# A change to a kernel

A Trainium2 kernel in Tile for eight cores. Each change is traced through the code before it is run; then its result is given, and at the end why.

## The inputs

From the reference program:

~~~python
D_MODEL = 2048
BATCH = 1
SEQ = 512
DEPTH = 1
CHUNK = 64
LEFT_CHUNKS = 8
BAND = LEFT_CHUNKS + 1
N_HEADS = 16
HEAD_DIM = 64
ATTN_WIDTH = N_HEADS * HEAD_DIM
MAX_REL = 128
POOL_WINDOWS = (2, 4, 8, 16)
N_POOL_GROUPS = len(POOL_WINDOWS)
POOL_WIDTH = D_MODEL // 2
POOL_GROUP = POOL_WIDTH // N_POOL_GROUPS
IN_WIDTH = 3 * ATTN_WIDTH + POOL_WIDTH + 2 * D_MODEL
D_FF = ((8 * D_MODEL + 3 * 256 - 1) // (3 * 256)) * 256
EPS = 1e-6
NEG_INF = -1e30
kernel_name = "hybrid_chunk_attn_pool_gated_block"
_drawn_inputs = setup_float32
def setup_float32(seed: int = 0) -> dict:
    key = jax.random.key(0)
    ks = jax.random.split(key, 16)
    f32 = jnp.float32
    def nrm(k, shape, fan_in):
        return jax.random.normal(k, shape, f32) * (fan_in ** -0.5)
    def gain(k, shape):
        return 1.0 + 0.02 * jax.random.normal(k, shape, f32)
    return {
        "x": jax.random.normal(ks[0], (BATCH, SEQ, D_MODEL), f32),
        "norm_mix": gain(ks[1], (DEPTH, D_MODEL)),
        "w_in": nrm(ks[2], (DEPTH, D_MODEL, IN_WIDTH), D_MODEL),
        "rel_bias": 0.1 * jax.random.normal(ks[3], (DEPTH, N_HEADS, 2 * MAX_REL + 1), f32),
        "pool_w": nrm(ks[4], (DEPTH, N_POOL_GROUPS, POOL_GROUP, POOL_GROUP), POOL_GROUP),
        "pool_scale": gain(ks[5], (DEPTH, POOL_WIDTH)),
        "w_branch_a": nrm(ks[6], (DEPTH, ATTN_WIDTH, D_MODEL), ATTN_WIDTH),
        "w_branch_b": nrm(ks[7], (DEPTH, POOL_WIDTH, D_MODEL), POOL_WIDTH),
        "w_out": nrm(ks[8], (DEPTH, D_MODEL, D_MODEL), D_MODEL),
        "norm_ffn": gain(ks[9], (DEPTH, D_MODEL)),
        "w_gate_up": nrm(ks[10], (DEPTH, D_MODEL, 2 * D_FF), D_MODEL),
        "w_down": nrm(ks[11], (DEPTH, D_FF, D_MODEL), D_FF),
        "norm_final": gain(ks[12], (D_MODEL,)),
    }
def setup_float32(seed=0):
    import zlib
    import numpy as np
    out = dict(_drawn_inputs(seed))
    spreads = {}
    factors = {'norm_mix': 5.199,
     'rel_bias': 8.0,
     'pool_scale': 5.705,
     'norm_ffn': 14.193,
     'norm_final': 8.448}
    for name, (base, spread) in spreads.items():
        noise = np.random.default_rng([zlib.crc32(name.encode()), seed]).standard_normal(out[name].shape)
        drawn = base * np.exp(spread * noise) if base else spread * noise
        out[name] = __import__('jax').numpy.asarray(drawn.astype(out[name].dtype))
    for name, factor in factors.items():
        out[name] = (out[name] * factor).astype(out[name].dtype)
    return out
def setup_inputs():
    return {k: jnp.asarray(v).astype(jnp.bfloat16) for k, v in setup_float32(0).items()}
~~~

## The kernel

This version passes the check below.

~~~python
import math
from contextlib import ExitStack
import ml_dtypes
import numpy as np
import concourse.bass as bass
import concourse.tile as tile
from concourse import mybir
BF = mybir.dt.bfloat16
F32 = mybir.dt.float32
ACT = mybir.ActivationFunctionType
ALU = mybir.AluOpType
AX = mybir.AxisListType
ALL = ("core_a", "core_b", "hbm")
GROUPS = [list(range(8))]
D = 2048
S = 512
FF = 5632
FFC = 704
EPS = 1e-6
def input_shard_spec():
    return {
        "w_branch_a": (None, None, ALL),
        "w_branch_b": (None, None, ALL),
        "w_out": (None, None, ALL),
        "w_down": (None, None, ALL),
    }
def _consts():
    ident = np.eye(128)
    cb = np.concatenate([ident, np.fliplr(ident), 2.0 * ident, np.ones((128, 256))], axis=1).astype(ml_dtypes.bfloat16)
    cf = np.eye(128, dtype=np.float32)
    band = np.zeros((4, 128, 3, 128), np.float32)
    for g, w in enumerate((2, 4, 8, 16)):
        for t in range(128):
            n = min(t + 1, w)
            for s in range(max(0, t + 1 - w), t + 1):
                band[g, s, 0, t] += 1.0 / n
                band[g, s, 1, t] += 1.0 / w
            band[g, t, 0, t] -= 1.0
            band[g, t, 1, t] -= 1.0
            for s in range(t + 1 - w, 0):
                band[g, 128 + s, 2, t] += 1.0 / w
    return cb, cf, band.reshape(4 * 128, 384).astype(ml_dtypes.bfloat16)
def kernel(tc, ins, outs):
    nc = tc.nc
    cb_np, cf_np, band_np = _consts()
    cb_d = nc.inline_tensor(cb_np, name="c_bf")
    cf_d = nc.inline_tensor(cf_np, name="c_f32")
    band_d = nc.inline_tensor(band_np, name="c_band")
    x = ins["x"][0]
    w_in = ins["w_in"][0]
    rb = ins["rel_bias"][0]
    out = outs[0][0]
    pid = nc.partition_id(engines=[mybir.EngineType.SP])
    pida = nc.scalar.partition_id()
    es = ExitStack()
    with es:
        cp = es.enter_context(tc.sbuf_pool(name="cp", bufs=1))
        wp = es.enter_context(tc.sbuf_pool(name="wp", bufs=1))
        rp = es.enter_context(tc.sbuf_pool(name="rp", bufs=1))
        sp = es.enter_context(tc.sbuf_pool(name="sp", bufs=2))
        ps = es.enter_context(tc.psum_pool(name="ps", bufs=1))
        def mm_ps(nm="mm"):
            return ps.tile([128, 512], F32, tag="mm", bufs=6, name=nm)
        def tr_ps(nm="tr"):
            return ps.tile([128, 1024], BF, tag="tr", bufs=2, name=nm)
        cb = cp.tile([128, 640], BF, name="cb")
        identf_t = cp.tile([128, 128], F32, name="cf")
        identf = identf_t[:]
        ident = cb[:, 0:128]
        anti = cb[:, 128:256]
        ident2 = cb[:, 256:384]
        ones = cb[:, 384:640]
        wa = wp.tile([128, 8, 256], BF, name="wa")
        wc = wp.tile([128, 8, 256], BF, name="wc")
        wo = wp.tile([128, 16, 256], BF, name="wo")
        wgu = wp.tile([128, 16, 2 * FFC], BF, name="wgu")
        mall = [rp.tile([128, 8, 512], BF, name=f"mall{h}") for h in range(2)]
        xall = [rp.tile([128, 8, 516], BF, name=f"xall{h}") for h in range(2)]
        yall = xall
        ypay = [rp.tile([128, 512], BF, name=f"ypay{h}") for h in range(2)]
        mpay = [rp.tile([128, 512], BF, name=f"mpay{h}") for h in range(2)]
        xpay = [rp.tile([128, 516], BF, name=f"xpay{h}") for h in range(2)]
        Rb = cp.tile([128, 512], F32, name="Rb")
        R2b = cp.tile([128, 512], F32, name="R2b")
        rcol = cp.tile([128, 4], F32, name="rcol")
        tg = cp.tile([128, 2, 4, 256], BF, name="tg")
        x1 = [cp.tile([128, 2, 256], BF, name=f"x1_{h}") for h in range(2)]
        aT = [cp.tile([128, 6, 256], BF, name=f"aT{h}") for h in range(2)]
        gv = cp.tile([26, 128], BF, name="gv")
        gT = cp.tile([128, 26], F32, name="gT")
        gfin = cp.tile([128, 256], BF, name="gfin")
        gmix, psc, gffn = gT[:, 0:16], gT[:, 16:24], gT[:, 24:26]
        mhalf = cp.tile([128, 2], F32, name="mhalf")
        nc.gpsimd.memset(mhalf[:], -0.5)
        warm = cp.tile([128, 512], BF, name="warm")
        nc.vector.memset(warm[:], 1.0)
        s1 = es.enter_context(ExitStack())
        s1p = s1.enter_context(tc.sbuf_pool(name="s1p", bufs=1))
        xT = s1p.tile([128, 16, 512], BF, name="xT")
        win = s1p.tile([128, 16, 1024], BF, name="win")
        qk = s1p.tile([128, 2, 512], BF, name="qk")
        vu = s1p.tile([128, 4, 256], BF, name="vu")
        han = s1p.tile([128, 2, 3, 128], BF, name="han")
        band = s1p.tile([128, 3, 128], BF, name="band")
        pwT = s1p.tile([128, 4, 2, 256], BF, name="pwT")
        xo = s1p.tile([128, 4, 256], BF, name="xo")
        rbx = warm[0:2, :]
        cst = s1p.tile([128, 2], BF, name="cst")
        sqj = wc[:].rearrange("p k n -> p (k n)")
        xr = [s1p.tile([128, 2048], BF, name=f"xr{t}", tag="xr", bufs=3) for t in range(4)]
        pw = s1p.tile([128, 8, 256], BF, name="pw", tag="xr", bufs=3)
        wb = s1p.tile([128, 8, 256], BF, name="wb", tag="xr", bufs=3)
        dp = es.enter_context(tc.tile_pool(name="dp", bufs=1, space=bass.MemoryType.DRAM))
        rbd = dp.tile([2, 512], BF, name="rbd")
        ld = nc.sync.dma_start
        lda = nc.scalar.dma_start
        def wcols(k0, n, ks=slice(0, 16)):
            return w_in[128 * ks.start:128 * ks.stop, bass.ds(pid * n + k0, n)].rearrange("(k p) n -> p k n", p=128)
        lda(out=cb[:], in_=cb_d[:, :])
        ld(out=xr[0][:], in_=x[0:128, :])
        lda(out=gv[0:16, :], in_=ins["norm_mix"][0].rearrange("(k p) -> k p", p=128))
        lda(out=gv[16:24, :], in_=ins["pool_scale"][0].rearrange("(k p) -> k p", p=128))
        lda(out=gv[24:26, :], in_=ins["norm_ffn"][0, bass.ds(pida * 256, 256)].rearrange("(k p) -> k p", p=128))
        ld(out=xr[1][:], in_=x[128:256, :])
        for k in (0, 8):
            ld(out=win[:, k:k + 8, 512:768], in_=wcols(4096, 256, slice(k, k + 8)))
        lda(out=identf, in_=cf_d[:, :])
        ld(out=win[:, :, 768:1024], in_=wcols(6144, 256))
        for n, c0 in enumerate((0, 1024)):
            ld(out=win[:, :, n * 128:(n + 1) * 128], in_=wcols(c0, 128))
        lda(out=rbx[:, 0:257], in_=rb[bass.ds(pida * 2, 2), :])
        ld(out=xr[2][:], in_=x[256:384, :])
        ld(out=xr[3][:], in_=x[384:512, :])
        for n, c0 in enumerate((2048, 3072)):
            ld(out=win[:, :, 256 + n * 128:384 + n * 128], in_=wcols(c0, 128))
        ld(out=band[:], in_=band_d[bass.ds((pid // 2) * 128, 128), :].rearrange("p (a t) -> p a t", a=3))
        nc.vector.tensor_copy(rbx[:, 257:512], rbx[:, 256:257].to_broadcast([2, 255]))
        nc.vector.tensor_scalar(rbx, rbx, 8.0, None, op0=ALU.mult)
        lda(out=rbd[:], in_=rbx)
        for h in range(2):
            for m, off in enumerate((1, 129)):
                src = rbd[h:h + 1, off:off + 128]
                hsrc = bass.AP(tensor=src.tensor, offset=src.offset, ap=[[1, 128], [1, 128]])
                lda(out=han[:, h, m, :], in_=hsrc)
            src = rbd[h:h + 1, 256:257]
            lda(out=cst[:, h:h + 1], in_=bass.AP(tensor=src.tensor, offset=src.offset, ap=[[0, 128], [1, 1]]))
        ld(out=pw[:], in_=ins["pool_w"][0].rearrange("g (a p) e -> p (g a) e", p=128))
        ld(out=wb[:], in_=ins["w_branch_b"][0].rearrange("(k p) n -> p k n", p=128))
        ld(out=wa[:], in_=ins["w_branch_a"][0].rearrange("(k p) n -> p k n", p=128))
        ld(out=xo[:], in_=x[:, bass.ds(pid * 256, 256)].rearrange("(t p) n -> p t n", p=128))
        ld(out=wo[:], in_=ins["w_out"][0].rearrange("(k p) n -> p k n", p=128))
        wguv = ins["w_gate_up"][0]
        for c0, f0, n in ((0, 0, 704), (768, FF, 640), (704, FF + 640, 64)):
            for k in range(0, 16, 4):
                ld(out=wgu[:, k:k + 4, c0:c0 + n],
                   in_=wguv[k * 128:(k + 4) * 128, bass.ds(pid * FFC + f0, n)].rearrange("(k p) n -> p k n", p=128))
        src = ins["norm_final"][bass.ds(pid * 256, 256)]
        ld(out=gfin[:], in_=src.unsqueeze(0).to_broadcast([128, 256]))
        mm = nc.tensor.matmul
        def rstd(dst, ss):
            nc.vector.tensor_scalar(dst, ss, 1.0 / D, EPS, op0=ALU.mult, op1=ALU.add)
            nc.gpsimd.tensor_tensor(dst, dst, mhalf[:, 0:dst.shape[-1]], ALU.pow)
        def rows_bcast(dst, cols):
            p = mm_ps("rbc")
            for i, c in enumerate(cols):
                rx = sp.tile([128, 128], F32, name="rx")
                nc.vector.tensor_copy(rx[:], c.to_broadcast([128, 128]))
                mm(p[:, 128 * i:128 * (i + 1)], lhsT=rx[:], rhs=identf, start=True, stop=True)
            nc.vector.tensor_copy(dst, p[:, 0:256])
        def bc3(ap2, n):
            return ap2.unsqueeze(1).to_broadcast([128, n, ap2.shape[-1]])
        def warmup():
            p = mm_ps("warm")
            for _ in range(9):
                mm(p[:], lhsT=warm[:, 0:128], rhs=warm[:], start=True, stop=True)
        def gains():
            p = tr_ps("gtr")
            nc.tensor.transpose(p[:, 0:26], gv[:], ident[0:26, 0:26])
            nc.vector.tensor_copy(gT[:], p[:, 0:26])
        def xpose(t):
            for b in range(2):
                p = tr_ps("xtr")
                for j in range(8):
                    k = 8 * b + j
                    nc.tensor.transpose(p[:, 128 * j:128 * (j + 1)], xr[t][:, 128 * k:128 * (k + 1)], ident)
                g = gmix[:, 8 * b:8 * b + 5].unsqueeze(2).to_broadcast([128, 5, 128])
                nc.vector.tensor_tensor(xT[:, 8 * b:8 * b + 5, 128 * t:128 * (t + 1)],
                                        p[:, 0:640].rearrange("p (k t) -> p k t", k=5), g, ALU.mult)
                for j in range(5, 8):
                    k = 8 * b + j
                    nc.scalar.activation(xT[:, k, 128 * t:128 * (t + 1)], p[:, 128 * j:128 * j + 128], ACT.Copy,
                                         scale=gmix[:, k:k + 1])
            ss = sp.tile([128, 1], F32, name="ss")
            nc.scalar.activation(sqj, xr[t][:], ACT.Square, accum_out=ss[:])
            rstd(rcol[:, t:t + 1], ss[:])
        def rb_half(hf):
            rows_bcast(Rb[:, 256 * hf:256 * hf + 256], [rcol[:, 2 * hf + i:2 * hf + i + 1] for i in range(2)])
        def proj(p, hf, c0, m, ks=range(16)):
            tk = slice(256 * hf, 256 * hf + 256)
            for k in ks:
                mm(p[:, 256 * m:256 * m + 256], lhsT=win[:, k, c0 + 128 * m:c0 + 128 * m + 128], rhs=xT[:, k, tk],
                   start=(k == 0), stop=(k == 15))
        def qk_evac(p, hf):
            tk = slice(256 * hf, 256 * hf + 256)
            nc.vector.tensor_tensor(qk[:, :, tk], p[:].rearrange("p (m t) -> p m t", m=2), bc3(Rb[:, tk], 2), ALU.mult)
        def vu_mm(t):
            p = mm_ps("vup")
            for k in range(16):
                mm(p[:, 0:256], lhsT=xT[:, k, 128 * t:128 * t + 128], rhs=win[:, k, 256:512], start=(k == 0), stop=(k == 15))
            nc.scalar.activation(vu[:, t, :], p[:, 0:256], ACT.Copy, scale=rcol[:, t:t + 1])
        def gates_evac(p, hf, ab):
            tk = slice(256 * hf, 256 * hf + 256)
            z = sp.tile([128, 2, 256], F32, name="zg", tag="zf")
            nc.vector.tensor_tensor(z[:], p[:].rearrange("p (m t) -> p m t", m=2), bc3(Rb[:, tk], 2), ALU.mult)
            nc.scalar.activation(tg[:, hf, 2 * ab:2 * ab + 2, :], z[:], ACT.Tanh, scale=0.5)
        def gates(hf, ab):
            p = mm_ps("gp")
            for m in range(2):
                proj(p, hf, 512 + 256 * ab, m)
            gates_evac(p, hf, ab)
        Ps, PTs = {}, {}
        def scores(t):
            P = Ps[t] = s1p.tile([128, 2, 512], BF, name="P", bufs=2)
            nk = 128 * (t + 1)
            sps = []
            for h in range(2):
                s = mm_ps("sp")
                sps.append(s)
                hp = slice(64 * h, 64 * h + 64)
                mm(s[:, 0:nk], lhsT=qk[hp, 0, 128 * t:128 * t + 128], rhs=qk[hp, 1, 0:nk], start=True, stop=False)
            for h in range(2):
                s = sps[h]
                if t >= 2:
                    mm(s[:, 0:nk - 256], lhsT=han[:, h, 2, :], rhs=ones[:, 0:nk - 256], start=False, stop=False)
                if t >= 1:
                    mm(s[:, nk - 256:nk - 128], lhsT=han[:, h, 1, :], rhs=anti, start=False, stop=False)
                mm(s[:, nk - 128:nk], lhsT=han[:, h, 0, :], rhs=anti, start=False, stop=True)
                mx = sp.tile([128, 1], F32, name="mx")
                nc.vector.tensor_reduce(mx[:], s[:, 0:nk], AX.X, ALU.max)
                nb = sp.tile([128, 1], F32, name="nb")
                nc.vector.tensor_scalar(nb[:], mx[:], -0.125, None, op0=ALU.mult)
                sm = sp.tile([128, 1], F32, name="sm")
                nc.scalar.activation(P[:, h, 0:nk], s[:, 0:nk], ACT.Exp, bias=nb[:], scale=0.125, accum_out=sm[:])
                rs = sp.tile([128, 1], F32, name="rs")
                nc.vector.reciprocal(rs[:], sm[:])
                nc.vector.tensor_scalar(P[:, h, 0:nk], P[:, h, 0:nk], rs[:], None, op0=ALU.mult)
        def ptrans(t):
            P = Ps[t]
            nk = 128 * (t + 1)
            pt = tr_ps("ptr")
            for h in range(2):
                for j in range(t + 1):
                    nc.tensor.transpose(pt[:, 512 * h + 128 * j:512 * h + 128 * j + 128], P[:, h, 128 * j:128 * j + 128], ident)
            PT = PTs[t] = s1p.tile([128, 2, 512], BF, name="PT", bufs=2)
            nc.vector.tensor_copy(PT[:, :, 0:nk], pt[:].rearrange("p (h k) -> p h k", h=2)[:, :, 0:nk])
        def pv(yp, t):
            PT = PTs[t]
            c0 = 128 * (t % 2)
            for h in range(2):
                for j in range(t + 1):
                    mm(yp[64 * h:64 * h + 64, c0:c0 + 128], lhsT=vu[:, j, 64 * h:64 * h + 64],
                       rhs=PT[:, h, 128 * j:128 * j + 128], start=(j == 0), stop=(j == t))
            mm(yp[:, 256 + c0:256 + c0 + 128], lhsT=vu[:, t, 128:256], rhs=band[:, 0 if t == 0 else 1, :],
               start=True, stop=(t == 0))
            if t >= 1:
                mm(yp[:, 256 + c0:256 + c0 + 128], lhsT=vu[:, t - 1, 128:256], rhs=band[:, 2, :], start=False, stop=True)
        def y_evac(yp, hf):
            nc.scalar.activation(ypay[hf][:], yp[:], ACT.Copy)
        def fold_tr(g):
            p = tr_ps("pwtr")
            for a in range(2):
                for e in range(2):
                    nc.tensor.transpose(p[:, 256 * e + 128 * a:256 * e + 128 * a + 128], pw[:, 2 * g + a, 128 * e:128 * e + 128], ident)
            sc = psc[:, 2 * g:2 * g + 2].unsqueeze(2).to_broadcast([128, 2, 256])
            nc.vector.tensor_tensor(pwT[:, g], p[:, 0:512].rearrange("p (e c) -> p e c", e=2), sc, ALU.mult)
        def fold_mm(g):
            p = mm_ps("wcp")
            for a in range(2):
                for e in range(2):
                    mm(p[:, 256 * a:256 * a + 256], lhsT=pwT[:, g, e, 128 * a:128 * a + 128],
                       rhs=wb[:, 2 * g + e, :], start=(e == 0), stop=(e == 1))
            nc.scalar.activation(wc[:, 2 * g:2 * g + 2, :], p[:].rearrange("p (a n) -> p a n", a=2), ACT.Copy)
        def merge(hf):
            pa, pb = mm_ps("pa"), mm_ps("pb")
            for m in range(2):
                for k in range(8):
                    mm(pa[:, 256 * m:256 * m + 256], lhsT=wa[:, k, 128 * m:128 * m + 128],
                       rhs=yall[hf][:, k, 0:256], start=(k == 0), stop=(k == 7))
                for k in range(8):
                    mm(pb[:, 256 * m:256 * m + 256], lhsT=wc[:, k, 128 * m:128 * m + 128],
                       rhs=yall[hf][:, k, 256:512], start=(k == 0), stop=(k == 7))
                c = slice(256 * m, 256 * m + 256)
                t1 = sp.tile([128, 256], F32, name="t1", tag="zf")
                t2 = sp.tile([128, 256], F32, name="t2", tag="zf")
                nc.vector.scalar_tensor_tensor(t1[:], tg[:, hf, m, :], 1.0, pa[:, c], op0=ALU.add, op1=ALU.mult)
                nc.vector.scalar_tensor_tensor(t2[:], tg[:, hf, 2 + m, :], 1.0, pb[:, c], op0=ALU.add, op1=ALU.mult)
                nc.vector.tensor_tensor(mpay[hf][:, c], t1[:], t2[:], ALU.add)
        def wout(hf):
            p = mm_ps("op")
            sq = sp.tile([128, 2, 256], BF, name="sq1", bufs=1)
            for m in range(2):
                c = slice(256 * m, 256 * m + 256)
                for k in range(16):
                    mm(p[:, c], lhsT=wo[:, k, 128 * m:128 * m + 128],
                       rhs=mall[hf][:, k // 2, 256 * (k % 2):256 * (k % 2) + 256], start=(k == 0), stop=False)
                for i in range(2):
                    mm(p[:, 256 * m + 128 * i:256 * m + 128 * i + 128], lhsT=xo[:, 2 * hf + i, 128 * m:128 * m + 128], rhs=ident2,
                       start=False, stop=(i == 1))
                nc.scalar.activation(sq[:, m, :], p[:, c], ACT.Square, scale=0.5)
                nc.vector.tensor_scalar(xpay[hf][:, c], p[:, c], 0.5, gffn[:, m:m + 1], op0=ALU.mult, op1=ALU.mult)
                nc.vector.tensor_scalar(x1[hf][:, m, :], p[:, c], 0.5, None, op0=ALU.mult)
            return sq
        def x_stats(hf, sq):
            p = mm_ps("ssp")
            for i in range(2):
                for m in range(2):
                    mm(p[:, i:i + 1], lhsT=sq[:, m, 128 * i:128 * i + 128], rhs=ones[:, 0:1], start=(m == 0), stop=(m == 1))
            nc.vector.tensor_copy(xpay[hf][:, 512:514], p[:, 0:2])
            nc.vector.tensor_tensor(xpay[hf][:, 514:516], p[:, 0:2], xpay[hf][:, 512:514], ALU.subtract)
        def ffn_rows(hf):
            ss = sp.tile([128, 2], F32, name="ss2")
            nc.vector.tensor_reduce(ss[:], xall[hf][:, :, 512:516].rearrange("p r (l t) -> p t r l", l=2), AX.XY, ALU.add)
            r2 = sp.tile([128, 2], F32, name="r2")
            rstd(r2[:], ss[:])
            rows_bcast(R2b[:, 256 * hf:256 * hf + 256], [r2[:, i:i + 1] for i in range(2)])
        def gu_mm(hf, p, c, c0):
            for k in range(16):
                mm(p[:, c:c + 256], lhsT=wgu[:, k, c0:c0 + 128], rhs=xall[hf][:, k // 2, 256 * (k % 2):256 * (k % 2) + 256],
                   start=(k == 0), stop=(k == 15))
        def gu_last(hf, mid=None):
            tk = slice(256 * hf, 256 * hf + 256)
            p = mm_ps("gup")
            gu_mm(hf, p, 0, 640)
            if mid:
                mid()
            z = sp.tile([128, 256], F32, name="zf5", tag="zf")
            nc.vector.tensor_tensor(z[:], p[:, 0:256], R2b[:, tk], ALU.mult)
            s = sp.tile([128, 256], F32, name="sf5", tag="sf")
            nc.scalar.activation(s[64:128, :], z[0:64, :], ACT.Silu)
            nc.vector.tensor_tensor(aT[hf][64:128, 5, :], s[64:128, :], z[64:128, :], ALU.mult)
        def gu_tile(hf, j):
            tk = slice(256 * hf, 256 * hf + 256)
            p = mm_ps("gup")
            for gu in range(2):
                gu_mm(hf, p, 256 * gu, gu * 768 + 128 * j)
            z = sp.tile([128, 2, 256], F32, name="zf")
            nc.vector.tensor_tensor(z[:], p[:].rearrange("p (m t) -> p m t", m=2), bc3(R2b[:, tk], 2), ALU.mult)
            s = sp.tile([128, 256], F32, name="sf")
            nc.scalar.activation(s[:], z[:, 0, :], ACT.Silu)
            nc.vector.tensor_tensor(aT[hf][:, j, :], s[:], z[:, 1, :], ALU.mult)
        with tc.collective(replica_groups=GROUPS, sems=6,
                           shared_outs=[b[:] for b in (*mall, *xall)]) as cc:
            def bcast(i, dst, src, whole):
                inc = cc.remote_dma_broadcast_einops(dst, src, remote_sem=cc.sems[i], repeat="R p f -> S p R f")
                cc.wait_inc(cc.sems[i], inc, acquire=[whole])
            with tc.manual_schedule(engines={mybir.EngineType.PE}):
                warmup()
                gains()
                xpose(0)
                xpose(1)
                gp = [mm_ps("gp") for m in range(2)]
                for k in (0, 8):
                    for m in range(2):
                        proj(gp[m], 0, 512, m, range(k, k + 8))
                rb_half(0)
                for m in range(2):
                    z = sp.tile([128, 256], F32, name="zg0", tag="zf")
                    nc.vector.tensor_tensor(z[:], gp[m][:, 256 * m:256 * m + 256], Rb[:, 0:256], ALU.mult)
                    nc.scalar.activation(tg[:, 0, m, :], z[:], ACT.Tanh, scale=0.5)
                gates(0, 1)
                p = mm_ps("qkp")
                for m in range(2):
                    proj(p, 0, 0, m)
                qk_evac(p, 0)
                for h in range(2):
                    nc.vector.tensor_scalar(han[:, h, 2, :], cst[:, h:h + 1].to_broadcast([128, 128]), 1.0 / 128, None, op0=ALU.mult)
                    nc.vector.memset(han[0:64, h, 0, 0:64], -1e30)
                xpose(2)
                xpose(3)
                scores(0)
                p = mm_ps("qkp")
                proj(p, 1, 0, 0)
                rb_half(1)
                scores(1)
                proj(p, 1, 0, 1)
                qk_evac(p, 1)
                vu_mm(0)
                ptrans(0)
                ptrans(1)
                vu_mm(1)
                yp = mm_ps("yp")
                pv(yp, 0)
                pv(yp, 1)
                y_evac(yp, 0)
                bcast(0, yall[0][:, :, 0:512], ypay[0][:], yall[0][:])
                vu_mm(2)
                vu_mm(3)
                for g in range(4):
                    fold_tr(g)
                    if g >= 2:
                        fold_mm(g - 2)
                scores(2)
                fold_mm(2)
                fold_mm(3)
                scores(3)
                merge(0)
                bcast(2, mall[0][:], mpay[0][:], mall[0][:])
                ptrans(2)
                ptrans(3)
                yp = mm_ps("yp")
                pv(yp, 2)
                pv(yp, 3)
                y_evac(yp, 1)
                bcast(1, yall[1][:, :, 0:512], ypay[1][:], yall[1][:])
                gates(1, 0)
                sq = wout(0)
                p = mm_ps("gp")
                proj(p, 1, 768, 0)
                x_stats(0, sq)
                bcast(4, xall[0][:], xpay[0][:], xall[0][:])
                proj(p, 1, 768, 1)
                gates_evac(p, 1, 1)
                merge(1)
                bcast(3, mall[1][:], mpay[1][:], mall[1][:])
                gu_last(0, lambda: ffn_rows(0))
                gu_tile(0, 0)
                sq = wout(1)
                s1.close()
                s2p = es.enter_context(tc.sbuf_pool(name="s2p", bufs=1, reuse_waits="tile"))
                wdn = s2p.tile([128, 44, 256], BF, name="wdn")
                wdv = ins["w_down"][0]
                wd5 = wdv.rearrange("(c r) n -> r c n", c=8)
                for j in range(5):
                    ld(out=wdn[:, 8 * j:8 * j + 8, :], in_=wd5[128 * j:128 * j + 128, :, :])
                for e in range(2):
                    ld(out=wdn[64 * e:64 * e + 64, 40:44, :], in_=wd5[640:704, e::2, :])
                actall = [s2p.tile([128, 8, 1280], BF, name=f"actall{h}") for h in range(2)]
                hx = [s2p.tile([128, 8, 256], BF, name=f"hx{h}") for h in range(2)]
                xfp = [s2p.tile([128, 258], BF, name=f"xfp{t}") for t in range(4)]
                xf = [xall[t // 2][:, :, 258 * (t % 2):258 * (t % 2) + 258] for t in range(4)]
                gu_tile(0, 1)
                x_stats(1, sq)
                bcast(5, xall[1][:], xpay[1][:], xall[1][:])
        def down(t):
            hf, i = t // 2, t % 2
            p = mm_ps("dn")
            tk = slice(128 * i, 128 * i + 128)
            for j in range(6):
                for c in range(8 if j < 5 else 4):
                    if j < 5:
                        lt = actall[hf][:, c, 256 * j + 128 * i:256 * j + 128 * i + 128]
                    else:
                        lt = hx[hf][:, 2 * c, tk]
                    mm(p[:, 0:256], lhsT=lt, rhs=wdn[:, 8 * j + c, :], start=(j == 0 and c == 0), stop=(j == 5 and c == 3))
                if j == 0:
                    for m in range(2):
                        mm(p[:, 128 * m:128 * m + 128], lhsT=x1[hf][:, m, tk], rhs=ident, start=False, stop=False)
            ss = sp.tile([128, 1], F32, name="ssf")
            sj = sp.tile([128, 256], BF, name="sqf")
            nc.scalar.activation(sj[:], p[:, 0:256], ACT.Square, accum_out=ss[:])
            nc.vector.tensor_tensor(xfp[t][:, 0:256], p[:, 0:256], gfin[:], ALU.mult)
            nc.vector.tensor_copy(xfp[t][:, 256:257], ss[:])
            nc.vector.tensor_tensor(xfp[t][:, 257:258], ss[:], xfp[t][:, 256:257], ALU.subtract)
        with tc.collective(replica_groups=GROUPS, sems=8,
                           shared_outs=[b[:] for b in (*actall, *hx, *xall)]) as cc:
            def send_act(hf, i):
                return cc.remote_dma_broadcast_einops(actall[hf][:, :, 512 * i:min(512 * i + 512, 1280)],
                                                      aT[hf][:, 2 * i:min(2 * i + 2, 5), :].rearrange("p j t -> p (j t)"),
                                                      remote_sem=cc.sems[hf], repeat="R p f -> S p R f")
            def send_last(hf):
                inc = cc.remote_dma_broadcast_einops(hx[hf][0:64, :, :], aT[hf][64:128, 5, :], remote_sem=cc.sems[2 + hf],
                                                     repeat="R p f -> S p R f")
                cc.wait_inc(cc.sems[2 + hf], inc, acquire=[hx[hf][:]])
                ld(out=hx[hf][64:128, 0::2, :], in_=hx[hf][0:64, 1::2, :])
            def finish(t):
                inc = cc.remote_dma_broadcast_einops(xf[t], xfp[t][:], remote_sem=cc.sems[4 + t], repeat="R p f -> S p R f")
                cc.wait_inc(cc.sems[4 + t], inc, acquire=[xf[t]])
                ss = sp.tile([128, 1], F32, name="ssg")
                nc.vector.tensor_reduce(ss[:], xf[t][:, :, 256:258], AX.XY, ALU.add)
                r = sp.tile([128, 1], F32, name="rf")
                rstd(r[:], ss[:])
                o = mall[t % 2][:].rearrange("p r n -> p (r n)")[:, 2048 * (t // 2):2048 * (t // 2) + 2048].rearrange("p (r n) -> p r n", r=8)
                nc.vector.tensor_scalar(o, xf[t][:, :, 0:256], r[:], None, op0=ALU.mult)
                ld(out=out[128 * t:128 * t + 128, :], in_=o.rearrange("p r n -> p (r n)"))
            with tc.manual_schedule(engines={mybir.EngineType.PE}):
                send_last(0)
                inc = send_act(0, 0)
                for j in (2, 3):
                    gu_tile(0, j)
                inc += send_act(0, 1)
                gu_tile(0, 4)
                inc += send_act(0, 2)
                cc.wait_inc(cc.sems[0], inc, acquire=[actall[0][:]])
                gu_last(1, lambda: ffn_rows(1))
                send_last(1)
                inc = 0
                for i in range(3):
                    for j in range(2 * i, min(2 * i + 2, 5)):
                        gu_tile(1, j)
                    inc += send_act(1, i)
                cc.wait_inc(cc.sems[1], inc, acquire=[actall[1][:]])
                for t in range(4):
                    down(t)
                    finish(t)
~~~

## The check

Each version is built for the chip and then run in the instruction-level simulator with its race detector on. The run must end, and the outputs must be finite and agree with the reference within bounds. A version can fail by a data race, a semaphore race, a deadlock, NaN or inf, wrong values, a read of memory that it has not written, or a refusal by the build. The simulator fills memory that was never written with NaN and refuses most reads of bytes that still belong to an earlier tile. Tile gives a tile its slot at its first write; tiles of one tag take their slots in the order in which the code first writes them, while other ready work may be reordered; a deadlock over slots is found when the kernel is built.

## Change 1, to the kernel above

~~~diff
--- before.py
+++ after.py
@@ -51,7 +51,6 @@
     rb = ins["rel_bias"][0]
     out = outs[0][0]
     pid = nc.partition_id(engines=[mybir.EngineType.SP])
-    pida = nc.scalar.partition_id()
     es = ExitStack()
     with es:
         cp = es.enter_context(tc.sbuf_pool(name="cp", bufs=1))
@@ -74,7 +73,7 @@
         wc = wp.tile([128, 8, 256], BF, name="wc")
         wo = wp.tile([128, 16, 256], BF, name="wo")
         wgu = wp.tile([128, 16, 2 * FFC], BF, name="wgu")
-        mall = [rp.tile([128, 8, 512], BF, name=f"mall{h}") for h in range(2)]
+        mall = [rp.tile([128, 8, 516], BF, name=f"mall{h}") for h in range(2)]
         xall = [rp.tile([128, 8, 516], BF, name=f"xall{h}") for h in range(2)]
         yall = xall
         ypay = [rp.tile([128, 512], BF, name=f"ypay{h}") for h in range(2)]
@@ -86,7 +85,8 @@
         tg = cp.tile([128, 2, 4, 256], BF, name="tg")
         x1 = [cp.tile([128, 2, 256], BF, name=f"x1_{h}") for h in range(2)]
         aT = [cp.tile([128, 6, 256], BF, name=f"aT{h}") for h in range(2)]
-        gv = cp.tile([26, 128], BF, name="gv")
+        gv = cp.tile([16, 128], BF, name="gv")
+        gv2 = cp.tile([10, 128], BF, name="gv2")
         gT = cp.tile([128, 26], F32, name="gT")
         gfin = cp.tile([128, 256], BF, name="gfin")
         gmix, psc, gffn = gT[:, 0:16], gT[:, 16:24], gT[:, 24:26]
@@ -100,12 +100,12 @@
         win = s1p.tile([128, 16, 1024], BF, name="win")
         qk = s1p.tile([128, 2, 512], BF, name="qk")
         vu = s1p.tile([128, 4, 256], BF, name="vu")
-        han = s1p.tile([128, 2, 3, 128], BF, name="han")
+        han = s1p.tile([128, 2, 2, 128], BF, name="han")
         band = s1p.tile([128, 3, 128], BF, name="band")
         pwT = s1p.tile([128, 4, 2, 256], BF, name="pwT")
         xo = s1p.tile([128, 4, 256], BF, name="xo")
         rbx = warm[0:2, :]
-        cst = s1p.tile([128, 2], BF, name="cst")
+        rfar = s1p.tile([2, 1], F32, name="rfar")
         sqj = wc[:].rearrange("p k n -> p (k n)")
         xr = [s1p.tile([128, 2048], BF, name=f"xr{t}", tag="xr", bufs=3) for t in range(4)]
         pw = s1p.tile([128, 8, 256], BF, name="pw", tag="xr", bufs=3)
@@ -118,9 +118,7 @@
             return w_in[128 * ks.start:128 * ks.stop, bass.ds(pid * n + k0, n)].rearrange("(k p) n -> p k n", p=128)
         lda(out=cb[:], in_=cb_d[:, :])
         ld(out=xr[0][:], in_=x[0:128, :])
-        lda(out=gv[0:16, :], in_=ins["norm_mix"][0].rearrange("(k p) -> k p", p=128))
-        lda(out=gv[16:24, :], in_=ins["pool_scale"][0].rearrange("(k p) -> k p", p=128))
-        lda(out=gv[24:26, :], in_=ins["norm_ffn"][0, bass.ds(pida * 256, 256)].rearrange("(k p) -> k p", p=128))
+        lda(out=gv[:], in_=ins["norm_mix"][0].rearrange("(k p) -> k p", p=128))
         ld(out=xr[1][:], in_=x[128:256, :])
         for k in (0, 8):
             ld(out=win[:, k:k + 8, 512:768], in_=wcols(4096, 256, slice(k, k + 8)))
@@ -128,34 +126,37 @@
         ld(out=win[:, :, 768:1024], in_=wcols(6144, 256))
         for n, c0 in enumerate((0, 1024)):
             ld(out=win[:, :, n * 128:(n + 1) * 128], in_=wcols(c0, 128))
-        lda(out=rbx[:, 0:257], in_=rb[bass.ds(pida * 2, 2), :])
         ld(out=xr[2][:], in_=x[256:384, :])
         ld(out=xr[3][:], in_=x[384:512, :])
-        for n, c0 in enumerate((2048, 3072)):
-            ld(out=win[:, :, 256 + n * 128:384 + n * 128], in_=wcols(c0, 128))
-        ld(out=band[:], in_=band_d[bass.ds((pid // 2) * 128, 128), :].rearrange("p (a t) -> p a t", a=3))
-        nc.vector.tensor_copy(rbx[:, 257:512], rbx[:, 256:257].to_broadcast([2, 255]))
-        nc.vector.tensor_scalar(rbx, rbx, 8.0, None, op0=ALU.mult)
-        lda(out=rbd[:], in_=rbx)
-        for h in range(2):
-            for m, off in enumerate((1, 129)):
-                src = rbd[h:h + 1, off:off + 128]
-                hsrc = bass.AP(tensor=src.tensor, offset=src.offset, ap=[[1, 128], [1, 128]])
-                lda(out=han[:, h, m, :], in_=hsrc)
-            src = rbd[h:h + 1, 256:257]
-            lda(out=cst[:, h:h + 1], in_=bass.AP(tensor=src.tensor, offset=src.offset, ap=[[0, 128], [1, 1]]))
-        ld(out=pw[:], in_=ins["pool_w"][0].rearrange("g (a p) e -> p (g a) e", p=128))
-        ld(out=wb[:], in_=ins["w_branch_b"][0].rearrange("(k p) n -> p k n", p=128))
-        ld(out=wa[:], in_=ins["w_branch_a"][0].rearrange("(k p) n -> p k n", p=128))
-        ld(out=xo[:], in_=x[:, bass.ds(pid * 256, 256)].rearrange("(t p) n -> p t n", p=128))
-        ld(out=wo[:], in_=ins["w_out"][0].rearrange("(k p) n -> p k n", p=128))
+        def loads_mid():
+            ld(out=rbx[:, 0:257], in_=rb[bass.ds(pid * 2, 2), :])
+            for n, c0 in enumerate((2048, 3072)):
+                ld(out=win[:, :, 256 + n * 128:384 + n * 128], in_=wcols(c0, 128))
+            ld(out=band[:], in_=band_d[bass.ds((pid // 2) * 128, 128), :].rearrange("p (a t) -> p a t", a=3))
+            nc.vector.tensor_copy(rfar[:], rbx[:, 256:257])
+            nc.vector.tensor_scalar(rbx[:, 0:257], rbx[:, 0:257], rfar[:], 8.0, op0=ALU.subtract, op1=ALU.mult)
+            nc.vector.memset(rbx[:, 257:512], 0.0)
+            ld(out=rbd[:], in_=rbx)
+            ld(out=pw[:], in_=ins["pool_w"][0].rearrange("g (a p) e -> p (g a) e", p=128))
+            src = rbd[0:1, 1:129]
+            for h in range(2):
+                ld(out=han[:, h], in_=bass.AP(tensor=src.tensor, offset=src.offset + 512 * h, ap=[[1, 128], [128, 2], [1, 128]]))
+            ld(out=gv2[0:8, :], in_=ins["pool_scale"][0].rearrange("(k p) -> k p", p=128))
+            ld(out=gv2[8:10, :], in_=ins["norm_ffn"][0, bass.ds(pid * 256, 256)].rearrange("(k p) -> k p", p=128))
+            ld(out=wa[:], in_=ins["w_branch_a"][0].rearrange("(k p) n -> p k n", p=128))
+            ld(out=wb[:], in_=ins["w_branch_b"][0].rearrange("(k p) n -> p k n", p=128))
+            ld(out=xo[:], in_=x[:, bass.ds(pid * 256, 256)].rearrange("(t p) n -> p t n", p=128))
+            ld(out=wo[:], in_=ins["w_out"][0].rearrange("(k p) n -> p k n", p=128))
         wguv = ins["w_gate_up"][0]
-        for c0, f0, n in ((0, 0, 704), (768, FF, 640), (704, FF + 640, 64)):
-            for k in range(0, 16, 4):
-                ld(out=wgu[:, k:k + 4, c0:c0 + n],
-                   in_=wguv[k * 128:(k + 4) * 128, bass.ds(pid * FFC + f0, n)].rearrange("(k p) n -> p k n", p=128))
-        src = ins["norm_final"][bass.ds(pid * 256, 256)]
-        ld(out=gfin[:], in_=src.unsqueeze(0).to_broadcast([128, 256]))
+        def load_gu(pieces, gate=False):
+            for n, (c0, f0, w, k0, k1) in enumerate(pieces):
+                if gate and n == 0:
+                    nc.gpsimd.memset(wgu[0:1, k0:k0 + 1, c0:c0 + 1], 0.0)
+                ld(out=wgu[:, k0:k1, c0:c0 + w],
+                   in_=wguv[k0 * 128:k1 * 128, bass.ds(pid * FFC + f0, w)].rearrange("(k p) n -> p k n", p=128))
+        GA = [(0, 0, 704, k, k + 4) for k in range(0, 16, 4)]
+        UP = [(768, FF, 640, k, k + 4) for k in range(0, 16, 4)]
+        UL = [(704, FF + 640, 64, 0, 16)]
         mm = nc.tensor.matmul
         def rstd(dst, ss):
             nc.vector.tensor_scalar(dst, ss, 1.0 / D, EPS, op0=ALU.mult, op1=ALU.add)
@@ -173,10 +174,11 @@
             p = mm_ps("warm")
             for _ in range(9):
                 mm(p[:], lhsT=warm[:, 0:128], rhs=warm[:], start=True, stop=True)
-        def gains():
+        def gains(c0, gv):
+            n = gv.shape[0]
             p = tr_ps("gtr")
-            nc.tensor.transpose(p[:, 0:26], gv[:], ident[0:26, 0:26])
-            nc.vector.tensor_copy(gT[:], p[:, 0:26])
+            nc.tensor.transpose(p[:, 0:n], gv[:], ident[0:n, 0:n])
+            nc.vector.tensor_copy(gT[:, c0:c0 + n], p[:, 0:n])
         def xpose(t):
             for b in range(2):
                 p = tr_ps("xtr")
@@ -230,8 +232,6 @@
                 mm(s[:, 0:nk], lhsT=qk[hp, 0, 128 * t:128 * t + 128], rhs=qk[hp, 1, 0:nk], start=True, stop=False)
             for h in range(2):
                 s = sps[h]
-                if t >= 2:
-                    mm(s[:, 0:nk - 256], lhsT=han[:, h, 2, :], rhs=ones[:, 0:nk - 256], start=False, stop=False)
                 if t >= 1:
                     mm(s[:, nk - 256:nk - 128], lhsT=han[:, h, 1, :], rhs=anti, start=False, stop=False)
                 mm(s[:, nk - 128:nk], lhsT=han[:, h, 0, :], rhs=anti, start=False, stop=True)
@@ -296,19 +296,19 @@
                 nc.vector.scalar_tensor_tensor(t2[:], tg[:, hf, 2 + m, :], 1.0, pb[:, c], op0=ALU.add, op1=ALU.mult)
                 nc.vector.tensor_tensor(mpay[hf][:, c], t1[:], t2[:], ALU.add)
         def wout(hf):
-            p = mm_ps("op")
             sq = sp.tile([128, 2, 256], BF, name="sq1", bufs=1)
             for m in range(2):
+                p = mm_ps("op")
                 c = slice(256 * m, 256 * m + 256)
                 for k in range(16):
-                    mm(p[:, c], lhsT=wo[:, k, 128 * m:128 * m + 128],
+                    mm(p[:, 0:256], lhsT=wo[:, k, 128 * m:128 * m + 128],
                        rhs=mall[hf][:, k // 2, 256 * (k % 2):256 * (k % 2) + 256], start=(k == 0), stop=False)
                 for i in range(2):
-                    mm(p[:, 256 * m + 128 * i:256 * m + 128 * i + 128], lhsT=xo[:, 2 * hf + i, 128 * m:128 * m + 128], rhs=ident2,
+                    mm(p[:, 128 * i:128 * i + 128], lhsT=xo[:, 2 * hf + i, 128 * m:128 * m + 128], rhs=ident2,
                        start=False, stop=(i == 1))
-                nc.scalar.activation(sq[:, m, :], p[:, c], ACT.Square, scale=0.5)
-                nc.vector.tensor_scalar(xpay[hf][:, c], p[:, c], 0.5, gffn[:, m:m + 1], op0=ALU.mult, op1=ALU.mult)
-                nc.vector.tensor_scalar(x1[hf][:, m, :], p[:, c], 0.5, None, op0=ALU.mult)
+                nc.scalar.activation(sq[:, m, :], p[:, 0:256], ACT.Square, scale=0.5)
+                nc.vector.tensor_scalar(xpay[hf][:, c], p[:, 0:256], 0.5, gffn[:, m:m + 1], op0=ALU.mult, op1=ALU.mult)
+                nc.vector.tensor_scalar(x1[hf][:, m, :], p[:, 0:256], 0.5, None, op0=ALU.mult)
             return sq
         def x_stats(hf, sq):
             p = mm_ps("ssp")
@@ -353,9 +353,10 @@
             def bcast(i, dst, src, whole):
                 inc = cc.remote_dma_broadcast_einops(dst, src, remote_sem=cc.sems[i], repeat="R p f -> S p R f")
                 cc.wait_inc(cc.sems[i], inc, acquire=[whole])
-            with tc.manual_schedule(engines={mybir.EngineType.PE}):
+            with tc.manual_schedule(engines={mybir.EngineType.PE, mybir.EngineType.Pool}):
                 warmup()
-                gains()
+                loads_mid()
+                gains(0, gv)
                 xpose(0)
                 xpose(1)
                 gp = [mm_ps("gp") for m in range(2)]
@@ -373,7 +374,6 @@
                     proj(p, 0, 0, m)
                 qk_evac(p, 0)
                 for h in range(2):
-                    nc.vector.tensor_scalar(han[:, h, 2, :], cst[:, h:h + 1].to_broadcast([128, 128]), 1.0 / 128, None, op0=ALU.mult)
                     nc.vector.memset(han[0:64, h, 0, 0:64], -1e30)
                 xpose(2)
                 xpose(3)
@@ -393,8 +393,10 @@
                 pv(yp, 1)
                 y_evac(yp, 0)
                 bcast(0, yall[0][:, :, 0:512], ypay[0][:], yall[0][:])
+                load_gu(UL + GA + UP[:1], gate=True)
                 vu_mm(2)
                 vu_mm(3)
+                gains(16, gv2)
                 for g in range(4):
                     fold_tr(g)
                     if g >= 2:
@@ -404,7 +406,7 @@
                 fold_mm(3)
                 scores(3)
                 merge(0)
-                bcast(2, mall[0][:], mpay[0][:], mall[0][:])
+                bcast(2, mall[0][:, :, 0:512], mpay[0][:], mall[0][:])
                 ptrans(2)
                 ptrans(3)
                 yp = mm_ps("yp")
@@ -412,6 +414,8 @@
                 pv(yp, 3)
                 y_evac(yp, 1)
                 bcast(1, yall[1][:, :, 0:512], ypay[1][:], yall[1][:])
+                load_gu(UP[1:], gate=True)
+                ld(out=gfin[:], in_=ins["norm_final"][bass.ds(pid * 256, 256)].unsqueeze(0).to_broadcast([128, 256]))
                 gates(1, 0)
                 sq = wout(0)
                 p = mm_ps("gp")
@@ -421,23 +425,24 @@
                 proj(p, 1, 768, 1)
                 gates_evac(p, 1, 1)
                 merge(1)
-                bcast(3, mall[1][:], mpay[1][:], mall[1][:])
-                gu_last(0, lambda: ffn_rows(0))
-                gu_tile(0, 0)
-                sq = wout(1)
+                bcast(3, mall[1][:, :, 0:512], mpay[1][:], mall[1][:])
                 s1.close()
                 s2p = es.enter_context(tc.sbuf_pool(name="s2p", bufs=1, reuse_waits="tile"))
                 wdn = s2p.tile([128, 44, 256], BF, name="wdn")
+                actall = [s2p.tile([128, 8, 1280], BF, name=f"actall{h}") for h in range(2)]
+                hx = [s2p.tile([128, 8, 256], BF, name=f"hx{h}") for h in range(2)]
+                xfp = [s2p.tile([128, 258], BF, name=f"xfp{t}") for t in range(4)]
+                xf = [mall[t // 2][:, :, 258 * (t % 2):258 * (t % 2) + 258] for t in range(4)]
+                nc.gpsimd.memset(wdn[0:1, 0:1, 0:1], 0.0)
                 wdv = ins["w_down"][0]
                 wd5 = wdv.rearrange("(c r) n -> r c n", c=8)
                 for j in range(5):
                     ld(out=wdn[:, 8 * j:8 * j + 8, :], in_=wd5[128 * j:128 * j + 128, :, :])
                 for e in range(2):
                     ld(out=wdn[64 * e:64 * e + 64, 40:44, :], in_=wd5[640:704, e::2, :])
-                actall = [s2p.tile([128, 8, 1280], BF, name=f"actall{h}") for h in range(2)]
-                hx = [s2p.tile([128, 8, 256], BF, name=f"hx{h}") for h in range(2)]
-                xfp = [s2p.tile([128, 258], BF, name=f"xfp{t}") for t in range(4)]
-                xf = [xall[t // 2][:, :, 258 * (t % 2):258 * (t % 2) + 258] for t in range(4)]
+                gu_last(0, lambda: ffn_rows(0))
+                gu_tile(0, 0)
+                sq = wout(1)
                 gu_tile(0, 1)
                 x_stats(1, sq)
                 bcast(5, xall[1][:], xpay[1][:], xall[1][:])
@@ -462,7 +467,7 @@
             nc.vector.tensor_copy(xfp[t][:, 256:257], ss[:])
             nc.vector.tensor_tensor(xfp[t][:, 257:258], ss[:], xfp[t][:, 256:257], ALU.subtract)
         with tc.collective(replica_groups=GROUPS, sems=8,
-                           shared_outs=[b[:] for b in (*actall, *hx, *xall)]) as cc:
+                           shared_outs=[b[:] for b in (*actall, *hx, *mall)]) as cc:
             def send_act(hf, i):
                 return cc.remote_dma_broadcast_einops(actall[hf][:, :, 512 * i:min(512 * i + 512, 1280)],
                                                       aT[hf][:, 2 * i:min(2 * i + 2, 5), :].rearrange("p j t -> p (j t)"),
@@ -472,17 +477,18 @@
                                                      repeat="R p f -> S p R f")
                 cc.wait_inc(cc.sems[2 + hf], inc, acquire=[hx[hf][:]])
                 ld(out=hx[hf][64:128, 0::2, :], in_=hx[hf][0:64, 1::2, :])
-            def finish(t):
+            def send(t):
                 inc = cc.remote_dma_broadcast_einops(xf[t], xfp[t][:], remote_sem=cc.sems[4 + t], repeat="R p f -> S p R f")
                 cc.wait_inc(cc.sems[4 + t], inc, acquire=[xf[t]])
+            def finish(t):
                 ss = sp.tile([128, 1], F32, name="ssg")
                 nc.vector.tensor_reduce(ss[:], xf[t][:, :, 256:258], AX.XY, ALU.add)
                 r = sp.tile([128, 1], F32, name="rf")
                 rstd(r[:], ss[:])
-                o = mall[t % 2][:].rearrange("p r n -> p (r n)")[:, 2048 * (t // 2):2048 * (t // 2) + 2048].rearrange("p (r n) -> p r n", r=8)
+                o = xall[t % 2][:].rearrange("p r n -> p (r n)")[:, 2048 * (t // 2):2048 * (t // 2) + 2048].rearrange("p (r n) -> p r n", r=8)
                 nc.vector.tensor_scalar(o, xf[t][:, :, 0:256], r[:], None, op0=ALU.mult)
                 ld(out=out[128 * t:128 * t + 128, :], in_=o.rearrange("p r n -> p (r n)"))
-            with tc.manual_schedule(engines={mybir.EngineType.PE}):
+            with tc.manual_schedule(engines={mybir.EngineType.PE, mybir.EngineType.Pool}):
                 send_last(0)
                 inc = send_act(0, 0)
                 for j in (2, 3):
@@ -499,6 +505,12 @@
                         gu_tile(1, j)
                     inc += send_act(1, i)
                 cc.wait_inc(cc.sems[1], inc, acquire=[actall[1][:]])
+            with tc.manual_schedule(engines={mybir.EngineType.PE, mybir.EngineType.Pool, mybir.EngineType.DVE,
+                                             mybir.EngineType.Activation}):
                 for t in range(4):
                     down(t)
-                    finish(t)
+                    send(t)
+                    if t in (1, 2):
+                        finish(t - 1)
+                finish(2)
+                finish(3)
~~~

### Trace

1. The hunks, in diff order:
 - `pida` goes; every dynamic load uses `pid` on SP.
 - `mall` widens to [128, 8, 516].
 - `gv` splits into `gv` [16,128] and `gv2` [10,128].
 - `han` loses plane 2, `cst` goes, `rfar` [2,1] F32 arrives.
 - Loads move into `loads_mid` and `load_gu`, the latter with gating Pool memsets.
 - `gains` takes a column and a tile.
 - `scores` loses the far-bias matmul.
 - `wout` takes one "mm" PSUM tile per `m`.
 - Pool joins the manual schedules; DVE and Activation join the last one.
 - `bcast(2)` and `bcast(3)` write columns 0:512 of `mall`.
 - `s1.close()` and the `s2p` tiles move ahead of `gu_last(0)`, `gu_tile(0, 0)` and `wout(1)`.
 - `xf` moves to `mall`, `o` to `xall`; `finish` splits into `send` and `finish`.

2. Space. `mall` grows 2·8·4·2 = 128 B and `gv2` adds 256 B. `han` shrinks by 512 B. With `s1p` open the net is a shrink of 128 B, so no sum is needed there.

3. Does the bias still mean the same? Row values become (rb − rb[256])·8 in columns 0:257 and 0 in 257:512. Formerly keys more than one tile back received 128·(cst/128) = 8·rb[256]; now they receive 0. Every score of a head therefore shifts by one constant, which softmax cancels. The `rfar` operand is a [2,1] F32 pointer scalar on the same two partitions as `rbx`, written by the preceding copy; Tile supplies the wait. Legal.

4. Does the merged Hankel load read the right places? Element (p, m, j) of head h is 1 + 512h + p + 128m + j. For h=0, m=0 it spans 1..255; for m=1, 129..383, the old offsets. The maximum for h=1 is 1+512+127+128+127 = 895, below 1024. `rbd` is written whole by `ld(out=rbd[:], in_=rbx)` first. The `-1e30` memset still follows the load in code. Closed.

5. Does `rbx`, a view of `warm`, clash with `warmup()`? `loads_mid()` now follows `warmup()`, so the DMA waits as a tracked WAR on the nine matmuls. The rows are fully replaced before `rbd` is stored. Closed.

6. The "xr" tag, three slots: xr0, xr1, xr2; xr3 takes xr0's after `xpose(0)`; `pw` takes xr1's after `xpose(1)`; `wb` takes xr2's after `xpose(2)`. Could a blocked SP queue starve `xpose`? `gv` is loaded on the Activation queue, and `xr[2]`, `xr[3]` precede `loads_mid`. `han` sits behind `pw`, but `scores(0)` comes after `xpose(3)` on PE. No cycle.

7. `gains(0, gv)` transposes 16 columns into gT[:, 0:16] and `gains(16, gv2)` 10 columns into 16:26. The Trainium skill's PSUM page says a 2-byte transpose writes slots in pairs, so an odd count would be a hazard; 16 and 10 are even. `psc` is first read in `fold_tr`, after `gains(16, gv2)`; `gffn` in `wout(0)`, later still. All 26 columns are written before their reads.

8. `load_gu`: the gate of the first call writes wgu[0:1, 0:1, 704:705], that of the second wgu[0:1, 4:5, 768:769]. Each lies inside the first DMA of its call, which overwrites it. Coverage: GA columns 0:704, UL 704:768, UP 768:1408, with k = 0..16 over both calls. `gu_last(0)` comes after both. A Pool memset into SBUF is legal.

9. `wout` PSUM: each `m` has its own bank, `start=(k == 0)` over 0:256, then two adds of `ident2` products without start. The first-matmul flag comes first in its bank, so the partial sums stay. One more "mm" slot per call is returned after three evacuations. Closed.

10. `mall` as final exchange. Might a peer's `xf` write hit `mall` while it is read? `send(t)` follows `down(t)`, which needs `actall` pieces from every core; those come after each core's `wout(1)` on PE, the last `mall` reader. For `o`, `xall[t % 2]` flat ends at 4096 of 4128, and its last `gu_tile` readers are tracked locally. xf[0] and xf[1] are columns 0:258 and 258:516, disjoint. Closed.

11. Pool, DVE and Activation in written order. Last part: down 0, send 0, down 1, send 1, finish 0, down 2, send 2, finish 1, down 3, send 3, finish 2, finish 3. Each finish uses a send already written, and all cores issue the same sequence. Written order has each producer first, so no cycle appears.

12. The moved `s1.close()`. Which `s1p` tiles are used after it? `gu_last`, `gu_tile` and `ffn_rows` use `wgu`, `xall`, `aT`, `R2b`, and `x_stats` uses `sq`, `ones` and `xpay`: none in `s1p`. `wout(1)` runs `mm(p[:, 128 * i:128 * i + 128], lhsT=xo[:, 2 * hf + i, 128 * m:128 * m + 128], rhs=ident2,`. And `xo = s1p.tile([128, 4, 256], BF, name="xo")` is untouched by the diff. Before, `sq = wout(1)` stood before `s1.close()`; now it stands after. So xo[:, 2:4] is read four times from a closed pool.

13. Is xo's memory claimed by another tile? In declaration order, xT 16384 + win 32768 + qk 2048 + vu 2048 + han 1024 + band 768 + pwT 4096 puts `xo` at 59136..61184. From the same base `s2p` has wdn 0..22528, actall0 ..43008, actall1 43008..63488. On that layout the bytes of `xo` go to `actall[1]`.

14. Could the contents still survive? `actall[1]` is first filled by `send_act(1, i)` of peers, after `gu_tile(1, ...)`, which needs `bcast(5)` from every core and so follows this core's `wout(1)`. The data would still be there in time if releases counted accesses traced after the close. `wdn`, the early writer, does not cover `xo` on this layout. So wrong bytes are not certain; what is certain is a read through a tile whose pool has been given back, with later tiles allocated over it. How the builder treats that is not in the printed lines.

15. Weighing. Bias, gains, gating, PSUM and final exchange all close. One fault stands: `wout(1)` reads `xo` after `s1.close()` while `s2p` owns that range. It is met at `wout(1)` on every schedule, as a read of memory no longer that tile's. The step 14 ordering leaves room for a pass if late accesses are counted in the release. Forecast: a refused read of `xo`, bytes owned by another tile.

Verdict before the run: it reads memory that it has not written, or goes out of bounds (chance of passing: 40 in 100).

### Result

The version deadlocked.

~~~text
concourse.bass_interp.DeadlockException: Deadlock detected!
Core 0, ins I-1020, BassTilePoolBoundary (release boundary of pool s1p) from kernel.py::429 deadlocked waiting for instruction I-1154, InstMatmult from kernel.py::307 to complete in instruction I-1020
Core 0, ins I-1020, BassTilePoolBoundary (release boundary of pool s1p) from kernel.py::429 deadlocked waiting for instruction I-1133, InstMatmult from kernel.py::307 to complete in instruction I-1020
Core 0, ins I-1020, BassTilePoolBoundary (release boundary of pool s1p) from kernel.py::429 deadlocked waiting for instruction I-1860, BassTileRelease from test.py::544 to start in instruction I-1020
Core 0, ins I-1021, BassTilePoolBoundary (alloc boundary of pool s2p) from kernel.py::430 deadlocked waiting for instruction I-1020, BassTilePoolBoundary (release boundary of pool s1p) from kernel.py::429 to start in instruction I-1021
Core 0, ins I-1033, InstMemset from kernel.py::436 deadlocked waiting for instruction I-1021, BassTilePoolBoundary (alloc boundary of pool s2p) from kernel.py::430 to complete in instruction I-1033
Core 0, ins I-1034, InstDMACopy from kernel.py::440 deadlocked waiting for instruction I-1033, InstMemset from kernel.py::436 to complete in instruction I-1034
Core 0, ins I-1034, InstDMACopy from kernels/kernel.p
~~~

## Trying a fix

Core 0's release boundary of `s1p` (I-1020, line 429) waits for matmuls I-1154 and I-1133 (line 307, the `ident2` products in `wout`) and for release I-1860, likely `xo`'s. The moved `s1.close()` put `wout(1)`, which reads `xo`, after it. Alloc boundary I-1021 (430) waits for I-1020, the `wdn` memset I-1033 (436) for I-1021, and the load I-1034 (440) for the memset; there the message is cut. The rest is recounted: Pool, now in written order, holds `ffn_rows(0)`'s `pow` behind that memset; PE holds `wout(1)` behind `gu_last(0)`, whose `rows_bcast` needs the `pow`. A repair must leave no `s1p` access after the close. Only `xo` has one; placing it in `wp` keeps the early `wdn` loads, which moving the close back would lose.

~~~diff
--- before.py
+++ after.py
@@ -104,5 +104,5 @@
         band = s1p.tile([128, 3, 128], BF, name="band")
         pwT = s1p.tile([128, 4, 2, 256], BF, name="pwT")
-        xo = s1p.tile([128, 4, 256], BF, name="xo")
+        xo = wp.tile([128, 4, 256], BF, name="xo")
         rbx = warm[0:2, :]
         rfar = s1p.tile([2, 1], F32, name="rfar")
~~~

With `xo` in `wp`, the `s1p` release depends only on work written before the close, so the memset, the `pow` and then `wout(1)` can proceed. The sum while `s1p` is open stays about 212640 bytes per partition, under about 212,800; with `s2p` it rises by 2048 to about 206848. What remains is a fault the deadlock hid, such as one in the final exchange through `mall` or in the new Pool order; neither shows a cycle in the code. Chance of passing: 83 in 100.

The patched version passed the check.

The run confirms that `xo` in `wp` ends the deadlock and that the tiles fit; it does not confirm the byte sums or that I-1860 is the release of `xo`, which stays a guess, and the patched version was not run on a chip. The patch cures the fault for the check; `xo` now holds 2048 bytes to the end. "A repair must leave no `s1p` access after the close" is too strong: the `wdn` memset behind `ffn_rows(0)`'s `pow` would also break the cycle.

## Why change 1 failed

The rule that decides is that a pool's release boundary waits for every use of its tiles, those written after its close included; the message shows this for `s1p`. Before the change `sq = wout(1)` stood ahead of `s1.close()`, no memset of `wdn` existed, and Pool was not held to written order, so nothing on the way to `wout(1)` waited for the release.

On a chip. The build stops while the instructions are being ordered, so no program exists and nothing reaches a chip.

The trace in hindsight. Step 12 found the late read of `xo`, but step 14 took the wrong turn from it. It allowed that "releases counted accesses traced after the close", yet took that case only as room for a pass. If releases count late accesses, the first writes to `s2p` wait for `wout(1)`; the trace never asked what `wout(1)` waits for.

Step 14's "what is certain is a read through a tile whose pool has been given back" and step 15's "a read of memory no longer that tile's" are false: by the message `s1p` is given back only after those matmuls, so `s2p` never owned the bytes when they would be read.

Step 11 is the other gap. It concludes "Written order has each producer first, so no cycle appears", but its listing covers only the last part. In the first part the Pool order is the `wdn` memset and then the pow in `rstd(r2[:], ss[:])`; the PE order is the `rows_bcast` matmuls, `gu_tile(0, 0)`, then `wout(1)`. Setting those two orders beside the `xo` read of step 12 gives the cycle. Step 15 is therefore also wrong to count the gating as closed: step 8 weighed only the two gates of `load_gu`, and the `wdn` memset, which step 1 does not list by name, is the gate in the cycle.

Step 13's byte sums recount correctly, but overlap was not what decided. The patched version keeps the early close and both written orders, and passes with `xo` outside `s1p`.

To carry over. When a pool's close moves earlier, list every tile of that pool read or written after it; each such use delays the pool's release. Then check whether an in-order engine puts a first write to the successor pool ahead of work which that late use needs.
